# A change to a kernel

A Trainium2 kernel in raw Bass. Each change is traced through the code before it is run; then its result is given, and at the end why.

## The inputs

From the reference program:

~~~python
D_MODEL = 1024
BATCH = 1
SEQ = 256
DEPTH = 2
N_MEM = 256
D_MIX = D_MODEL
CONV_HEADS = 4
CONV_DIM = D_MIX // 4
CONV_WIDTH = 3
REC_HEADS = 4
REC_DIM = D_MIX // 2
REC_HEAD_DIM = REC_DIM // REC_HEADS
REC_EXPAND = 128
REC_FDIM = REC_HEADS * REC_EXPAND
CHUNK = 64
POOL_DIM = D_MIX - CONV_DIM - REC_DIM
POOL_WINDOWS = (2, 4, 8, 16)
POOL_GROUP = POOL_DIM // len(POOL_WINDOWS)
D_IN = 3 * CONV_DIM + 2 * REC_FDIM + 2 * REC_DIM + POOL_DIM
CA_HEADS = 4
CA_HEAD_DIM = D_MODEL // CA_HEADS
D_FF = 2816
ALPHA = (2.0 * DEPTH) ** 0.25
BETA = (8.0 * DEPTH) ** -0.25
LN_EPS = 1e-5
RMS_EPS = 1e-6
GRID_W = 64
CTX_LEN = 256
N_MIXERS = 2
N_HEADS = 8
N_KV_HEADS = 2
HEAD_DIM = D_MODEL // N_HEADS
KV_REP = N_HEADS // N_KV_HEADS
QKV_DIM = (N_HEADS + 2 * N_KV_HEADS) * HEAD_DIM
Q_BLOCK = 128
WINDOW = 128
ROPE_THETA = 10000.0
NEG_INF = -1e30
N_WINDOW_LAYERS = DEPTH // N_MIXERS
PEER_HEADS = 8
PEER_TOPK = 16
N_KEYS = 128
N_EXPERTS = N_KEYS * N_KEYS
PEER_QDIM = 256
def setup_inputs(seed=0):
    out = dict(first_inputs(seed))
    for name, value in second_inputs(seed + 1).items():
        if name != "x":
            out[name + "_2"] = value
    return out
def setup_inputs(seed=0):
    import zlib
    import numpy as np
    out = dict(_drawn_inputs(seed))
    spreads = {}
    factors = {'rec_norm_g': 8.0,
     'pool_scale': 7.025,
     'norm1_gain_2': 8.0,
     'norm2_gain_2': 4.326,
     'q_norm_gain_2': 8.0,
     'k_norm_gain_2': 8.0,
     'attn_sinks_2': 8.0}
    for name, (base, spread) in spreads.items():
        noise = np.random.default_rng([zlib.crc32(name.encode()), seed]).standard_normal(out[name].shape)
        drawn = base * np.exp(spread * noise) if base else spread * noise
        out[name] = __import__('jax').numpy.asarray(drawn.astype(out[name].dtype))
    for name, factor in factors.items():
        out[name] = (out[name] * factor).astype(out[name].dtype)
    return out
~~~

## The kernel

This version passes the check below. Parts that the changes do not touch are left out, as marked.

~~~python
from contextlib import ExitStack, contextmanager
import numpy as np
import concourse.bass as bass
from concourse import mybir
F32 = mybir.dt.float32
BF16 = mybir.dt.bfloat16
U32 = mybir.dt.uint32
U8 = mybir.dt.uint8
ALU = mybir.AluOpType
ACT = mybir.ActivationFunctionType
AX = mybir.AxisListType.X
P = 128
D = 1024
KT = D // P
T = 256
NB = T // P
L = 2
FT = 2816 // P
# ... lines 19 to 24 left out
CA_SCALE = 256.0 ** -0.5
# ... lines 26 to 29 left out
N_KEYS = 128
N_EXPERTS = N_KEYS * N_KEYS
PEER_H = 8
TOPK = 16
SLOTS = PEER_H * TOPK
# ... lines 35 to 43 left out
GR = 8
FT_STEP = 4
FT_TURNS = (FT - 2) // FT_STEP
# ... lines 47 to 52 stand in the diff
LEVEL_DOTS = 3
LATE_DOTS = SLOTS - FF_SLOTS - EARLY_DOTS - 8 * LEVEL_DOTS
MIX_SUMS = 8, 16, 16
assert sum(MIX_SUMS) + FF_SLOTS == SLOTS
# ... lines 57 to 61 left out
    at, out = 0, {}
# ... lines 63 to 68 left out
    def __init__(self, eng, refills=()):
        self.eng, self.refills, self.loops, self.count = eng, refills, [], {}
    def begin(self, name):
        return 0 if name in self.refills else AHEAD.get(name, 0)
    def now(self, sem, back=0):
        v = self.count.setdefault(sem.name, self.begin(sem.name)) - back
        for reg, per in self.loops:
            if per.get(sem.name):
                v = reg * per[sem.name] + v
        return v
    def skip(self, sem, by):
        self.count[sem.name] = self.count.get(sem.name, self.begin(sem.name)) + by
    def next(self, sem, by=1):
        self.skip(sem, by)
        return self.now(sem)
    def adds(self, sem, by=1):
        self.skip(sem, by)
        return by
# ... lines 87 to 97 left out
def program(nc, a, out):
    with ExitStack() as ctx:
        def sems(names):
            return [ctx.enter_context(nc.semaphore(n)) for n in names.split()]
        (consts_in, window_in, vecs_in, masks_in, x_in, mem_in, ctx_in, subk_in) = sems(
            "consts_in window_in vecs_in masks_in x_in mem_in ctx_in subk_in")
        (chunk_done, gate_done, up_done, down_done) = sems(
            "chunk_done gate_done up_done down_done")
# ... lines 106 to 119 left out
        (c_silu, c_rows_in, c_rows_silu, ada_used, ada_taken, ada_done, mods_done) = sems(
            "c_silu c_rows_in c_rows_silu ada_used ada_taken ada_done mods_done")
        (sq2_done, ms2_done, std2_done, norm2_done, mod2_done) = sems(
            "sq2_done ms2_done std2_done norm2_done mod2_done")
        (qkv_taken, qk_sq_done, qk_ms_done, qk_std_done, rot_done, rot_taken, roped) = sems(
# ... lines 125 to 138 stand in the diff
        def sb(name, cols, dt=F32):
            return ctx.enter_context(nc.sbuf_tensor(name, [P, cols], dt))
        def view(tile, at, *dims):
            n = int(np.prod(dims))
            names = [f"d{i}" for i in range(len(dims))]
            if len(dims) == 1:
                return tile[:, at:at + n]
            return tile[:, at:at + n].rearrange(f"p ({' '.join(names)}) -> p {' '.join(names)}",
                                                **dict(zip(names[1:], dims[1:])))
        x_t = view(sb("x_t", KT * T), 0, KT, T)
        mem_tile = sb("mem_t", KT * T)
        mem_t = view(mem_tile, 0, KT, T)
# ... lines 151 to 158 stand in the diff
        vals = view(vals_tile, 0, 4, GROUPS * P)
        cc, n_consts = columns(CONSTS)
# ... lines 161 to 166 left out
        cur = sb("cur", n_first)
        second = sb("second", n_second)
        subk = view(sb("subk", L * 2 * N_KEYS), 0, L, 2, N_KEYS)
# ... lines 170 to 175 stand in the diff
        wts = sb("wts", SLOTS)
        stage = sb("stage", TURN_SLOTS)
        c_rows = fw[:, 0, 0:2, :]
        ada_unread = fw[:, 1, 0, :]
        ada_cols = view(dots, 0, FIRST_ADA, 2)
        zeros = sb("zeros", 512, BF16)
        iota_b = sb("iota_b", TOPK, BF16)
        eps = sb("eps", 2)
        cond = sb("cond", 2 * KT)
        std = sb("std", T)
        stats = sb("stats", 64)
        lbs = sb("lbs", 32)
        arena = sb("arena", 19044)
# ... lines 189 to 191 left out
        ident, mean_d, rot = const("ident"), const("mean_d"), const("rot")
        cos, sin, restart, iota = const("cos"), const("sin"), const("restart"), const("iota")
        rcount = const("rcount", 2, T)
        def vec(tile, where, name, i=0, n=1):
# ... lines 196 to 218 left out
        silu = view(arena, 17444, 2, T)
        hidden = view(arena, 17956, 2, T)
# ... lines 221 to 233 stand in the diff
        pt = view(arena, 9216, 4, REP * P)
        o_t = view(arena, 11264, HEADS, T)
        pq_t = view(arena, 4096, 16, T)
        cand = view(arena, 8192, PEER_H, TOPK * TOPK)
        top_v = view(arena, 12288, 2 * PEER_H, TOPK)
        top_iu = arena[:, 12544:12800].bitcast(U32).rearrange("p (j k) -> p j k", k=TOPK)
        cand2 = view(arena, 12800, PEER_H, TOPK * TOPK)
# ... lines 241 to 249 stand in the diff
        ps_c = ctx.enter_context(nc.psum_tensor("ps_c", [P, 512], F32))
        ps_d = ctx.enter_context(nc.psum_tensor("ps_d", [P, 512], F32))
        acc_t = view(ps_a, 0, KT, T)
        block = ctx.enter_context(nc.Block())
        @block.sync
        def _(eng):
            sp = Lane(eng, ("chunk_done", "gate_done", "up_done", "down_done"))
# ... lines 257 to 310 left out
            chunk_loads(a["second_w"], LAYER_1 + ADA_CHUNKS + 8, 4)
            eng.wait_ge(chunk_done, sp.now(chunk_done))
# ... lines 313 to 319 stand in the diff
        def _(eng):
            po = Lane(eng, ("row_used",))
            G = nc.gpsimd
            def pause():
                eng.sem_inc(pool_pause, 1)
            def gather(table, where, at=0, n=SLOTS):
# ... lines 326 to 341 left out
            for j in range(FIRST_ADA):
                if j >= GR:
                    eng.wait_ge(ada_used, j - GR + 1)
                eng.dma_start(rows[:, j % GR, :], a["ada_rows"][j]).then_inc(ada_in[j % GR], 16)
            eng.wait_ge(ada_used, FIRST_ADA)
# ... lines 347 to 368 stand in the diff
            mm = nc.tensor.matmul
            def chunk(s):
# ... lines 371 to 380 left out
            def fm_group(c, bank, src, act_ready=None):
# ... lines 382 to 389 left out
            def tm_group(c, bank, src):
                w = [chunk((c + t) % WR) for t in range(2)]
                for b in range(NB):
                    for k in range(KT):
                        ins = mm(bank[:, b * T:(b + 1) * T], src[:, k, b * P:(b + 1) * P],
                                 w[k // 4][:, (k % 4) * T:(k % 4 + 1) * T], start=k == 0, stop=k == KT - 1)
                        if b == NB - 1 and k in (3, 7):
                            ins.then_inc(chunk_done, pe.adds(chunk_done))
# ... lines 398 to 419 left out
            def rms():
                mean_of(sq2, ps_c[:, 0:T], mean_d, sq2_done, 4).then_inc(ms2_done, pe.adds(ms2_done))
# ... lines 422 to 486 left out
            def peer_scores(l):
# ... lines 488 to 490 left out
                for b in range(NB):
                    for g in range(PQ_CHUNKS // WR):
# ... lines 493 to 501 left out
                        for t in range(WR):
# ... lines 503 to 507 left out
                            ins.then_inc(chunk_done, pe.adds(chunk_done))
                    eng.wait_ge(pq_taken, pe.next(pq_taken, 2))
                    if b:
                        eng.wait_ge(tm_taken, pe.next(tm_taken))
                    for j in range(2 * PEER_H):
                        ins = mm(ps_a[:, j * N_KEYS:(j + 1) * N_KEYS], pq_t[:, j, b * P:(b + 1) * P],
# ... lines 514 to 519 stand in the diff
                    for b in range(NB):
                        ins = nc.tensor.transpose(acc_t[:, k, b * P:(b + 1) * P], h_tm[:, b, k * P:(k + 1) * P], ident)
                ins.then_inc(po_tm_done, pe.adds(po_tm_done))
            eng.sem_inc(chunk_done, AHEAD["chunk_done"])
            eng.sem_inc(gate_done, AHEAD["gate_done"])
            eng.sem_inc(up_done, AHEAD["up_done"])
# ... lines 526 to 677 left out
            for l in range(L):
                rms()
                if l == 0:
                    finish()
                    eng.wait_ge(x_final, pe.next(x_final, KT))
                qkv([0, 1, 2, 3, 4], True)
                if l == 1:
                    eng.wait_ge(window_in, 16)
# ... lines 686 to 717 stand in the diff
                        scale=D / P, bias=eps[:, 1:2]).then_inc(qk_std_done, ac.adds(qk_std_done))
                for n, g in enumerate(groups):
                    bank = ps_b[:, (g % 2) * 512:(g % 2 + 1) * 512]
                    gain = second[:, sc_["q_gain" if g < 4 else "k_gain"][0] + l:][:, 0:1]
                    eng.wait_ge(chunk_done, ac.next(chunk_done, 2))
                    act(view(arena, 9216 + 512 * g, 512), bank, ACT.Square).then_inc(qk_sq_done, ac.adds(qk_sq_done))
                    act(view(arena, 4096 + 512 * g, 512), bank, ACT.Copy, scale=gain).then_inc(
                        qkv_taken, ac.adds(qkv_taken))
                    if n:
                        deviation(groups[n - 1])
# ... lines 728 to 734 stand in the diff
                    eng.wait_ge(s_max, ac.next(s_max))
                    if sink:
                        act(stats[:, 16:20], stats[:, 12:16], ACT.Exp).then_inc(sink_exp, ac.adds(sink_exp))
                    for r in range(REP):
                        ins = act(probs[u % 2][:, r, 0:n], ps_a[:, r * 512:r * 512 + n], ACT.Exp, scale=SCALE,
                                  bias=stats[:, 4 + r:5 + r], accum_out=stats[:, 8 + r:9 + r])
# ... lines 741 to 755 left out
            def peer_scores(src, l, who):
                ac.skip(chunk_done, WO_CHUNKS)
                rms(src, l, 1, who, x_added)
                for b in range(NB):
                    for g in range(PQ_CHUNKS // WR):
                        if b and g == 2:
# ... lines 762 to 765 left out
                            ins.then_inc(tm_taken, ac.adds(tm_taken))
                        eng.wait_ge(chunk_done, ac.next(chunk_done, WR))
                        act(pq_t[:, WR * g:WR * (g + 1), b * P:(b + 1) * P],
# ... lines 769 to 783 stand in the diff
                        eng.wait_ge(chunk_done, ac.next(chunk_done, WR))
                        act(ada_row[0:2, half, :], ps_b[0:2, half * 512:(half + 1) * 512], ACT.Copy).then_inc(
                            ada_taken, ac.adds(ada_taken))
            def peer_gelu():
                eng.wait_ge(dots_done, ac.next(dots_done))
                act(wts[:, :], dots[:, :], ACT.Gelu_apprx_tanh).then_inc(gelu_done, ac.adds(gelu_done))
# ... lines 790 to 836 left out
            with ac.loop(L, chunk_done=MIX_CHUNKS, up_done=2 * FT, silu_done=2 * FT, hidden_done=2 * FT,
# ... lines 838 to 888 left out
                for b in range(NB):
                    eng.wait_ge(cmax_done, ac.next(cmax_done))
                    for h in range(CA_H):
                        ins = act(ca_e[b][:, h, :], ps_a[:, b * 1024 + h * T:b * 1024 + (h + 1) * T], ACT.Exp,
                                  scale=CA_SCALE, bias=stats[:, 24 + 4 * b + h:25 + 4 * b + h],
                                  accum_out=stats[:, 32 + 4 * b + h:33 + 4 * b + h])
# ... lines 895 to 910 left out
            for l in range(L):
                if l == 0:
                    eng.wait_ge(h_done, ac.now(h_done))
# ... lines 914 to 931 stand in the diff
            V = nc.vector
            def bcast(ap, *shape):
                return ap.to_broadcast([P, *shape])
# ... lines 935 to 958 left out
            def rms(src):
                eng.wait_ge(std2_done, ve.next(std2_done))
                V.reciprocal(std[:, :], std[:, :]).then_inc(dve_step, ve.adds(dve_step))
                eng.wait_ge(dve_step, ve.now(dve_step))
                for j in range(4):
                    V.tensor_tensor(h2[:, 2 * j:2 * j + 2, :], src[:, 2 * j:2 * j + 2, :],
                                                         bcast(std[:, :].unsqueeze(1), 2, T), ALU.mult).then_inc(
                                                             norm2_done, ve.adds(norm2_done))
# ... lines 967 to 1024 left out
            def gated_add(x, ps, l, part, who, added, ready=None):
                for k in range(KT):
                    if ready is not None and k % 2 == 0:
                        eng.wait_ge(ready, ve.next(ready, 2))
                    V.scalar_tensor_tensor(x[:, k, :], ps[:, k, :], mods[:, l, 24 * part + 16 + k, who:who + 1],
                                           x[:, k, :], ALU.mult, ALU.add).then_inc(added, ve.adds(added))
            def best_step(step, values, left, top, at):
                if step == 2:
                    return V.match_replace(left, top[:, 0:8], values, LOWEST)
                src, best = (values, slice(0, 8)) if step < 2 else (left, slice(8, 16))
                if step in (0, 3):
# ... lines 1036 to 1074 stand in the diff
                elif part == 1:
                    for c in range(2):
                        V.tensor_tensor(flat[c], bcast(place[c][:, s0:s1].unsqueeze(2), s1 - s0, TOPK),
                                        bcast(iota_b[:, :].unsqueeze(1), s1 - s0, TOPK),
                                        ALU.is_equal).then_inc(dve_step, ve.adds(dve_step))
                elif part == 2:
                    for c in range(2):
                        V.tensor_tensor(matches[c], matches[c], bcast(ids[:, h0:h1, c, :].unsqueeze(2), n, TOPK, TOPK),
                                        ALU.mult).then_inc(dve_step, ve.adds(dve_step))
# ... lines 1084 to 1089 stand in the diff
                    eng.wait_ge(dve_step, ve.now(dve_step))
                    V.tensor_tensor(sel[3][:, s0:s1], sel[2][:, s0:s1], sel[1][:, s0:s1], ALU.add).then_inc(
# ... lines 1092 to 1122 stand in the diff
                eng.wait_ge(row_used, ve.now(row_used, 1))
                V.scalar_tensor_tensor(acc[s % 2], rows[:, s, :], 1.0, h, ALU.mult, ALU.mult,
                                       accum_out=out).then_inc(row_used, ve.adds(row_used))
# ... lines 1126 to 1133 left out
            def some_slots(summing, h, at, n, acc):
                for q in range(at, at + n):
                    if summing:
                        sum_slot(q % GR, wts[:, q:q + 1], acc, q < 2)
                    else:
                        dot_slot(q % GR, h, dots[:, q:q + 1], acc)
            def turn_begin(summing, i, at):
                eng.wait_ge(dve_step, ve.now(dve_step))
                if summing:
                    eng.wait_ge(row_used, ve.now(row_used))
                    V.tensor_copy(stage[:, :], wts[:, bass.ds(i * TURN_SLOTS + at, TURN_SLOTS)]).then_inc(
                        dve_step, ve.adds(dve_step))
                    eng.wait_ge(dve_step, ve.now(dve_step))
            def turn_slots(summing, h, at, n, acc):
                for q in range(at, at + n):
                    if summing:
                        sum_slot(q % GR, stage[:, q:q + 1], acc)
                    else:
                        dot_slot(q % GR, h, stage[:, q:q + 1], acc)
            def turn_end(summing, i, at):
                if not summing:
                    eng.wait_ge(row_used, ve.now(row_used))
                    V.tensor_copy(dots[:, bass.ds(i * TURN_SLOTS + at, TURN_SLOTS)], stage[:, :]).then_inc(
                        dve_step, ve.adds(dve_step))
            def phase_end(summing, out, acc):
# ... lines 1159 to 1162 left out
                else:
                    eng.wait_ge(dve_step, ve.now(dve_step))
                    V.tensor_copy(dots[:, 0:1], dots[:, 0:1]).then_inc(dots_done, ve.adds(dots_done))
            def weigh(gate):
                eng.wait_ge(gelu_done, ve.next(gelu_done))
# ... lines 1168 to 1237 stand in the diff
            V.memset(eps[:, 1:2], RMS_EPS).then_inc(eps_set, ve.adds(eps_set))
            eng.sem_inc(row_used, AHEAD["row_used"])
            eng.sem_inc(hidden_done, AHEAD["hidden_done"])
# ... lines 1241 to 1517 left out
            for l in range(L):
# ... lines 1519 to 1523 left out
                qk_norm(range(5), True, T)
                attention([0, 1, 2, 3], l == 1)
                project_out(x_t, l, 0)
# ... lines 1527 to 1537 stand in the diff
    t = np.arange(T)
    c = {"ident": np.eye(P), "mean_d": np.full((P, P), 1.0 / D)}
    rot = np.zeros((P, P))
# ... lines 1541 to 1546 left out
    half = P // 2
# ... lines 1548 to 1552 left out
    count = np.stack([np.minimum(t + 1, w) for w in (2, 4, 8, 16)]).astype(np.float32)
# ... lines 1554 to 1564 left out
def laid_out(x):
# ... lines 1566 to 1575 left out
    def act(v):
        return v.T.reshape(KT, P, T).transpose(1, 0, 2)
# ... lines 1578 to 1602 left out
    rows = lambda v: np.broadcast_to(v.reshape(1, -1), (P, v.size))
# ... lines 1604 to 1607 left out
    return dict(consts=consts, masks=masks, window=window, vecs1=np.concatenate(vecs1, 1),
                vecs2=np.concatenate([parts[n].reshape(P, -1) for n in SECOND], 1),
                x_t=act(x["x"][0]), mem_t=act(x["mem"][0]), ctx_t=act(x["ctx_2"][0]), ffn=np.concatenate(ffn),
                mix_w=np.concatenate(mixw), second_w=np.concatenate(secw),
# ... lines 1612 to 1618 stand in the diff
    nc = bacc.Bacc("TRN2", target_bir_lowering=False, num_devices=1)
    arrays, args = {}, {}
    for name, v in laid_out({n: np.asarray(v) for n, v in inputs.items()}).items():
# ... lines 1622 to 1629 left out
~~~

## The check

Each version is built for the chip and then run in the instruction-level simulator with its race detector on. The run must end, and the outputs must be finite and agree with the reference within bounds. A version can fail by a data race, a semaphore race, a deadlock, NaN or inf, wrong values, a read of memory that it has not written, or a refusal by the build. The simulator fills memory that was never written with NaN and refuses most reads of bytes that still belong to an earlier tile. The race detector takes semaphore waits and drains, with what follows from them, as order. Queue order serves between TensorE's matmuls and transposes, except in the row-tile case below; on another engine it does not order a compute instruction's write after an earlier compute instruction's read, whatever the distance. It also counts as data races, when nothing orders them, two engines on one PSUM bank and 32-partition quadrant, reads included; two matmuls from different row tiles of one tiling mode into one bank and quadrant; and two Pool instructions in which different Q7 cores both read or both write the same 16 partitions, the cores being counted from each operand's start partition. A wait on an engine's compute instruction covers its earlier compute instructions. Most reads of SBUF or PSUM bytes last written under another tensor's name are refused, padding included.

## Change 1, to the kernel above

~~~diff
--- before.py
+++ after.py
@@ -47,6 +47,16 @@
 TURN_SLOTS = 2 * GR
 FT_SLOTS = TURN_SLOTS // FT_STEP
 EARLY_TILES = 10
+PAIRS = 7
+DIAGS = 3
+N_PAIRS = NB * SLOTS
+PEER_PARTS = ((0, 0, 2, (0,) * 15),
+              (0, 2, 4, (0, 0, 1) * 5),
+              (0, 4, 8, (1,) * 5 + (1, 0) * 5),
+              (1, 0, 8, (2,) * 5 + (1,) * 10))
+CTX_RMS, CTX_MEAN, CTX_STD, CTX_NORM, CTX_MOD = (SLOTS + s for s in (12, 16, 20, 24, 26))
+CTX_QKV, CTX_TAKE, CTX_STATS, CTX_DEV, CTX_KEYS = (SLOTS + s for s in (30, 34, 38, 42, 46))
+ADD_FIRST = SLOTS + 6
 HEAD_SLOTS = GR
 FF_SLOTS = HEAD_SLOTS + TURN_SLOTS * FT_TURNS
 EARLY_DOTS = 8
@@ -125,14 +135,17 @@
             "qkv_taken qk_sq_done qk_ms_done qk_std_done rot_done rot_taken roped")
         (s_done, s_max, sink_exp, s_exp, s_prob, pt_done, pt_taken, pv_done, pv_taken, x_added) = sems(
             "s_done s_max sink_exp s_exp s_prob pt_done pt_taken pv_done pv_taken x_added")
-        (tm_done, tm_taken, pq_taken, sc_done, sc_taken, keys_used, top_ready, top_exp, idx_done) = sems(
-            "tm_done tm_taken pq_taken sc_done sc_taken keys_used top_ready top_exp idx_done")
+        (tm_done, tm_taken, pq_taken, sc_done, sc_taken, top_ready, top_exp, idx_done) = sems(
+            "tm_done tm_taken pq_taken sc_done sc_taken top_ready top_exp idx_done")
         (idx_now_done, row_used, dots_done, gelu_done, pout_done, po_tm_done, x_final) = sems(
             "idx_now_done row_used dots_done gelu_done pout_done po_tm_done x_final")
+        (pair_used, dot_done, slot_gelu, diag_done, block_done) = sems(
+            "pair_used dot_done slot_gelu diag_done block_done")
         (pool_pause, dve_pause, dve_step, stored) = sems(
             "pool_pause dve_pause dve_step stored")
         weights_in = sems(" ".join(f"weights_{s}" for s in range(WR)))
         rows_in = sems(" ".join(f"rows_{s}" for s in range(GR)))
+        pairs_in = sems(" ".join(f"pairs_{s}" for s in range(PAIRS)))
         ff_in = [sems(f"{part}_in_0 {part}_in_1") for part in ("gate", "up", "down")]
         ada_in = sems(" ".join(f"ada_in_{s}" for s in range(GR)))
         ff_done = [gate_done, up_done, down_done]
@@ -151,8 +164,10 @@
         window = view(mem_tile, 0, NB, T)
         ctx_t = view(sb("ctx_t", KT * T), 0, KT, T)
         h_tm = view(sb("h_tm", NB * D), 0, NB, D)
-        rows = view(sb("rows", GR * D), 0, GR, D)
-        fw = view(sb("fw", 2 * 3 * D), 0, 2, 3, D)
+        ring = sb("ring", PAIRS * 2 * D)
+        rows = view(ring, 0, GR, D)
+        fw = view(ring, GR * D, 2, 3, D)
+        pairs = view(ring, 0, PAIRS, 2, D)
         wring = view(sb("wring", WR * D), 0, WR, D)
         keys_t = view(sb("keys_t", GROUPS * 2 * T), 0, GROUPS, 2 * T)
         vals_tile = sb("vals", 4 * T)
@@ -170,6 +185,7 @@
         mods = view(sb("mods", L * 48 * 2), 0, L, 48, 2)
         gains = view(sb("gains", L * 2 * 8 * 2), 0, L, 2, 8, 2)
         idx = view(sb("idx", NB * SLOTS, U32), 0, NB, SLOTS)
+        idx_v = vals_tile[:, 2 * T:3 * T].bitcast(U32).rearrange("p (b s) -> p b s", s=SLOTS)
         idx_now = view(sb("idx_now", 2 * GR, U32), 0, 2, GR)
         gates = view(sb("gates", NB * SLOTS), 0, NB, SLOTS)
         dots = sb("dots", SLOTS)
@@ -221,13 +237,14 @@
         sq2 = view(arena, 0, KT, T)
         probs = [view(arena, at, REP, 2 * T) for at in (0, 13312)]
         over_sum = [view(arena, 15360 + 512 * i, REP, P) for i in range(2)]
-        pscore = view(arena, 0, 2 * PEER_H, N_KEYS)
+        pscore = [view(arena, 2048 * b, 2 * PEER_H, N_KEYS) for b in range(NB)]
         h2 = view(arena, 2048, KT, T)
         top_i = arena[:, 10240:10368].bitcast(BF16).rearrange("p (j k) -> p j k", k=TOPK)
         place = [arena[:, 10368 + 64 * c:10432 + 64 * c].bitcast(BF16) for c in range(2)]
         top_sc = [view(arena, 10496 + 128 * b, PEER_H, TOPK) for b in range(NB)]
         sel = [view(arena, 10752 + 128 * i, SLOTS) for i in range(4)]
         pos_u = arena[:, 11520:11904].bitcast(U32)
+        diags = view(arena, 11904, DIAGS, P)
         qk_raw = view(arena, 4096, 10, T)
         qk_n = view(arena, 6656, 10, T)
         qk_r = view(arena, 9216, 10, T)
@@ -241,9 +258,7 @@
         onehot = [arena[:, at:at + D].bitcast(BF16).rearrange("p (h k a) -> p h k a", k=TOPK, a=TOPK)
                   for at in (8192, 12800)]
         pscore2 = view(arena, 14848, 2 * PEER_H, N_KEYS)
-        acc_second = [view(arena, 16896 + D * i, D) for i in range(2)]
-        list_now = [arena[:, 4096:5120], arena[:, 5120:6144], arena[:, 6144:6208],
-                    arena[:, 6208:6272].bitcast(U32)]
+        products = [view(arena, 16896 + D * i, D) for i in range(2)]
         ada_row = view(arena, 16896, 2, 512)
         ps_a = ctx.enter_context(nc.psum_tensor("ps_a", [P, 2048], F32))
         ps_b = ctx.enter_context(nc.psum_tensor("ps_b", [P, 1024], F32))
@@ -313,7 +328,7 @@
             eng.dma_start(window, a["window"]).then_inc(window_in, 16)
             chunk_loads(a["second_w"], LAYER_1 + ADA_CHUNKS, SECOND_CHUNKS)
             chunk_loads(a["second_w"], LAYER_1 + ADA_CHUNKS + PQ_AT, PQ_CHUNKS)
-            eng.wait_ge(x_final, sp.next(x_final, 3 * KT))
+            eng.wait_ge(x_final, sp.next(x_final, KT + L * NB * KT))
             eng.dma_start(out, x_t).then_inc(stored, 16)
             eng.wait_ge(stored, 16)
         @block.gpsimd
@@ -347,22 +362,28 @@
             pause()
             slots = dict(row_used=2 * SLOTS, idx_now_done=4 * SLOTS // (2 * GR),
                          **{f"rows_{s}": 64 * SLOTS // (2 * GR) for s in range(GR)})
+            rows_of_tables = a["peer_uv"].rearrange("n (c d) -> (n c) d", c=2)
             with po.loop(L, idx_done=1, **slots) as l:
                 eng.wait_ge(idx_done, po.next(idx_done))
                 pause()
-                where = idx[:, bass.ds(l, 1), :].rearrange("p a s -> p (a s)")
-                gather(a["peer_u"], where)
-                gather(a["peer_v"], where)
-            with po.loop(L, idx_done=3, **{k: 2 * v for k, v in slots.items()}):
-                for half in range(2):
-                    eng.wait_ge(idx_done, po.next(idx_done))
-                    pause()
-                    gather(a["peer_u"], idx[:, 0, :], half * (SLOTS // 2), SLOTS // 2)
-                gather(a["peer_v"], idx[:, 0, :])
-                eng.wait_ge(idx_done, po.next(idx_done))
-                pause()
-                gather(a["peer_u"], idx[:, 1, :])
-                gather(a["peer_v"], idx[:, 1, :])
+                gather(rows_of_tables, idx[:, bass.ds(l, 1), :].rearrange("p a s -> p (a s)"))
+                gather(rows_of_tables, idx_v[:, bass.ds(l, 1), :].rearrange("p a s -> p (a s)"))
+            eng.wait_ge(row_used, po.now(row_used))
+            for done in ff_done:
+                eng.wait_ge(done, po.next(done, L * 2 * FT))
+            for l in range(L):
+                for n in range(N_PAIRS):
+                    b, s = n // SLOTS, n % SLOTS
+                    if (b, s) in [(part[0], part[1] * TOPK) for part in PEER_PARTS]:
+                        eng.wait_ge(idx_done, po.next(idx_done))
+                        pause()
+                    if l or n >= PAIRS:
+                        eng.wait_ge(pair_used, po.next(pair_used))
+                    slot = (l * N_PAIRS + n) % PAIRS
+                    G.indirect_dma_start(
+                        pairs[:, slot, :, :].rearrange("p c d -> p (c d)"), None, a["peer_uv"],
+                        bass.IndirectOffsetOnAxis(ap=idx[:, b, s:s + 1], axis=0)).then_inc(
+                            pairs_in[slot], po.adds(pairs_in[slot], 16))
         @block.tensor
         def _(eng):
             pe = Lane(eng)
@@ -514,6 +535,34 @@
                                  subk[:, l, j % 2, :], start=True, stop=True)
                     ins.then_inc(sc_done, pe.adds(sc_done))
                 eng.wait_ge(sc_taken, pe.next(sc_taken))
+            def weighted_sums(l):
+                def ctx_piece(n):
+                    if n == CTX_MEAN:
+                        rms()
+                    elif n == CTX_QKV:
+                        fm_group(8, ps_b[:, 0:512], h2, mod_ready)
+                        tm_group(2, ps_b[:, 512:1024], h2)
+                    elif n == CTX_STATS:
+                        eng.wait_ge(qk_sq_done, pe.next(qk_sq_done))
+                        mm(ps_d[:, :], mean_d, view(arena, 9216 + 512 * 4, 512), start=True, stop=True).then_inc(
+                            qk_ms_done, pe.adds(qk_ms_done))
+                        eng.wait_ge(qkv_taken, pe.next(qkv_taken, 2))
+                        pe.skip(qk_std_done, 1)
+                for n in range(N_PAIRS):
+                    b = n // SLOTS
+                    if n % SLOTS == 0:
+                        for j in range(2):
+                            mm(ps_a[:, b * D + j * 512:b * D + (j + 1) * 512], zeros[:, 0:P], zeros[:, :], start=True,
+                               stop=False, skip_group_check=True)
+                    at = l * N_PAIRS + n
+                    eng.wait_ge(diag_done, pe.next(diag_done))
+                    for k in range(KT):
+                        ins = mm(ps_a[:, b * D + k * P:b * D + (k + 1) * P], pairs[:, at % PAIRS, 1, k * P:(k + 1) * P],
+                                 diags[:, at % DIAGS, :], start=False, stop=n % SLOTS == SLOTS - 1,
+                                 skip_group_check=True)
+                    ins.then_inc(pair_used, pe.adds(pair_used))
+                    if l == 0:
+                        ctx_piece(n)
             def finish():
                 eng.wait_ge(pout_done, pe.next(pout_done, NB))
                 for k in range(KT):
@@ -686,32 +735,36 @@
                 attention([0, 1, 2, 3], l == 1)
                 project_out()
                 peer_scores(l)
+                weighted_sums(l)
                 if l == 0:
-                    rms()
-                    qkv([4], False)
                     eng.wait_ge(roped, pe.next(roped))
-                finish()
         @block.scalar
         def _(eng):
             ac = Lane(eng)
             def act(out, in_, func, **k):
                 return nc.scalar.activation(out, in_, func, **k)
-            def rms(src, l, part, who, ready=None):
+            def squares(src, ready=None):
                 for j in range(4):
                     if ready is not None:
                         eng.wait_ge(ready, ac.next(ready, 2))
                     act(
                         sq2[:, 2 * j:2 * j + 2, :], src[:, 2 * j:2 * j + 2, :], ACT.Square).then_inc(
                             sq2_done, ac.adds(sq2_done))
+            def deviation():
                 eng.wait_ge(ms2_done, ac.next(ms2_done))
                 act(std[:, :], ps_c[:, 0:T], ACT.Sqrt, bias=eps[:, 1:2]).then_inc(std2_done, ac.adds(std2_done))
+            def modulate(l, part, who):
                 for k in range(KT):
                     if k % 2 == 0:
                         eng.wait_ge(norm2_done, ac.next(norm2_done))
                     act(h2[:, k, :], h2[:, k, :], ACT.Identity, scale=gains[:, l, part, k, who:who + 1],
                                             bias=mods[:, l, 24 * part + k, who:who + 1]).then_inc(
                                                 mod2_done, ac.adds(mod2_done))
-            def qkv(l, groups, first_block):
+            def rms(src, l, part, who, ready=None):
+                squares(src, ready)
+                deviation()
+                modulate(l, part, who)
+            def qkv(l, groups, first_block, deviations=True):
                 def deviation(g):
                     eng.wait_ge(qk_ms_done, ac.next(qk_ms_done))
                     act(view(arena, 9216 + 512 * g, 512), ps_a[:, (g % 2) * 512:(g % 2 + 1) * 512], ACT.Sqrt,
@@ -728,7 +781,8 @@
                 eng.wait_ge(chunk_done, ac.next(chunk_done, 2))
                 act(view(vals_tile, first_block * T, 512), ps_b[:, 512:1024], ACT.Copy).then_inc(
                     qkv_taken, ac.adds(qkv_taken))
-                deviation(groups[-1])
+                if deviations:
+                    deviation(groups[-1])
             def attention(blocks, sink):
                 n, units = len(blocks) * P, NB * GROUPS
                 def exps(u):
@@ -769,15 +823,41 @@
                             ps_b[:, (g % 2) * 512:(g % 2 + 1) * 512].rearrange("p (j t) -> p j t", t=P),
                             ACT.Copy).then_inc(pq_taken, ac.adds(pq_taken))
                     eng.wait_ge(sc_done, ac.next(sc_done))
-                    if b:
-                        eng.wait_ge(keys_used, ac.next(keys_used))
                     for j in range(4):
-                        ins = act(pscore[:, 4 * j:4 * j + 4, :], ps_a[:, j * 512:(j + 1) * 512], ACT.Copy)
+                        ins = act(pscore[b][:, 4 * j:4 * j + 4, :], ps_a[:, j * 512:(j + 1) * 512], ACT.Copy)
                     ins.then_inc(sc_taken, ac.adds(sc_taken))
-                ac.skip(keys_used, 1)
-            def top_exps(b):
+            def top_exps(b, h0=0, h1=PEER_H):
                 eng.wait_ge(top_ready, ac.next(top_ready))
-                act(top_sc[b], top_sc[b], ACT.Exp).then_inc(top_exp, ac.adds(top_exp))
+                act(top_sc[b][:, h0:h1, :], top_sc[b][:, h0:h1, :], ACT.Exp).then_inc(top_exp, ac.adds(top_exp))
+            def weighted_sums(l):
+                def gelus(n0, n1):
+                    for n in range(n0, n1):
+                        eng.wait_ge(dot_done, ac.next(dot_done))
+                        act(wts[:, n % SLOTS:n % SLOTS + 1], dots[:, n % SLOTS:n % SLOTS + 1],
+                            ACT.Gelu_apprx_tanh).then_inc(slot_gelu, ac.adds(slot_gelu))
+                        if l == 0:
+                            ctx_piece(n)
+                def ctx_piece(n):
+                    if n == CTX_RMS:
+                        eng.wait_ge(x_final, ac.now(x_final))
+                        squares(ctx_t)
+                    elif n == CTX_STD:
+                        deviation()
+                    elif n == CTX_MOD:
+                        modulate(1, 0, 1)
+                    elif n == CTX_TAKE:
+                        qkv(1, [4], 0, False)
+                    elif n == CTX_DEV:
+                        eng.wait_ge(qk_ms_done, ac.next(qk_ms_done))
+                        act(view(arena, 9216 + 512 * 4, 512), ps_d[:, :], ACT.Sqrt, scale=D / P,
+                            bias=eps[:, 1:2]).then_inc(qk_std_done, ac.adds(qk_std_done))
+                at = 0
+                for b, h0, h1, after in PEER_PARTS:
+                    gelus(at, at + sum(after[:10]))
+                    top_exps(b, h0, h1)
+                    gelus(at + sum(after[:10]), at + sum(after))
+                    at += sum(after)
+                gelus(at, N_PAIRS)
             def ada(n):
                 with ac.loop(n // (2 * WR), chunk_done=2 * WR, ada_taken=2):
                     for half in range(2):
@@ -914,18 +994,12 @@
                     rms(x_t, 0, 0, 0)
                     ac.skip(x_final, KT)
                 else:
+                    ac.skip(x_final, KT)
                     rms(x_t, l, 0, 0, x_final)
                 qkv(l, range(5), 2)
                 attention([0, 1, 2, 3], l == 1)
                 peer_scores(x_t, l, 0)
-                top_exps(0)
-                peer_gelu()
-                top_exps(1)
-                if l == 0:
-                    eng.wait_ge(x_final, ac.now(x_final))
-                    rms(ctx_t, 1, 0, 1)
-                    qkv(1, [4], 0)
-                peer_gelu()
+                weighted_sums(l)
         @block.vector
         def _(eng):
             ve = Lane(eng, ("down_done",))
@@ -1036,39 +1110,34 @@
                     return V.max(top[:, best], src)
                 return V.max_index(at[:, best], top[:, best], src)
             places = pos_u[:, 0:SLOTS].rearrange("p (h k) -> p h k", k=TOPK)
-            key_lists = (pscore, pscore2, top_v, top_iu)
+            key_lists = [(pscore[b], pscore2, top_v, top_iu) for b in range(NB)]
             sum_lists = [(cand, cand2, top_sc[b], places) for b in range(NB)]
             def sums_of_best(h0, h1):
                 eng.wait_ge(dve_step, ve.now(dve_step))
-                ins = V.tensor_copy(top_i[:, 2 * h0:2 * h1, :], top_iu[:, 2 * h0:2 * h1, :])
-                if h1 == PEER_H:
-                    ins.then_inc(keys_used, ve.adds(keys_used))
-                else:
-                    ins.then_inc(dve_step, ve.adds(dve_step))
+                V.tensor_copy(top_i[:, 2 * h0:2 * h1, :], top_iu[:, 2 * h0:2 * h1, :]).then_inc(
+                    dve_step, ve.adds(dve_step))
                 halves = top_v.rearrange("p (h c) a -> p h c a", c=2)
                 V.tensor_tensor(cand[:, h0:h1, :].rearrange("p h (a b) -> p h a b", b=TOPK),
                                 bcast(halves[:, h0:h1, 0, :].unsqueeze(3), h1 - h0, TOPK, TOPK),
                                 bcast(halves[:, h0:h1, 1, :].unsqueeze(2), h1 - h0, TOPK, TOPK),
                                 ALU.add).then_inc(dve_step, ve.adds(dve_step))
-                eng.wait_ge(keys_used, ve.now(keys_used))
             ID_PARTS = 5
-            def expert_ids(l, b, part, h0=0, h1=PEER_H):
+            def expert_ids(l, b, part, h0=0, h1=PEER_H, split=False):
                 n, s0, s1 = h1 - h0, h0 * TOPK, h1 * TOPK
                 ids = top_i.rearrange("p (h c) a -> p h c a", c=2)
                 matches = [o[:, h0:h1] for o in onehot]
                 flat = [o.rearrange("p h k a -> p (h k) a") for o in matches]
                 eng.wait_ge(dve_step, ve.now(dve_step))
                 if part == 0:
-                    if h1 == PEER_H:
-                        V.tensor_copy(stats[:, 0:8], top_sc[b][:, :, 0]).then_inc(dve_step, ve.adds(dve_step))
+                    V.tensor_copy(stats[:, h0:h1], top_sc[b][:, h0:h1, 0]).then_inc(dve_step, ve.adds(dve_step))
                     V.tensor_scalar(pos_u[:, SLOTS + s0:SLOTS + s1], pos_u[:, s0:s1], 4, None,
                                     ALU.logical_shift_right).then_inc(dve_step, ve.adds(dve_step))
                     V.tensor_scalar(pos_u[:, 2 * SLOTS + s0:2 * SLOTS + s1], pos_u[:, s0:s1], 15, None,
                                     ALU.bitwise_and).then_inc(dve_step, ve.adds(dve_step))
                     eng.wait_ge(dve_step, ve.now(dve_step))
-                    if h1 == PEER_H:
-                        V.tensor_tensor(top_sc[b], top_sc[b], bcast(stats[:, 0:8].unsqueeze(2), PEER_H, TOPK),
-                                        ALU.subtract).then_inc(top_ready, ve.adds(top_ready))
+                    V.tensor_tensor(top_sc[b][:, h0:h1, :], top_sc[b][:, h0:h1, :],
+                                    bcast(stats[:, h0:h1].unsqueeze(2), n, TOPK),
+                                    ALU.subtract).then_inc(top_ready, ve.adds(top_ready))
                     for c in range(2):
                         V.tensor_copy(place[c][:, s0:s1], pos_u[:, (1 + c) * SLOTS + s0:(1 + c) * SLOTS + s1]).then_inc(
                             dve_step, ve.adds(dve_step))
@@ -1084,6 +1153,18 @@
                 elif part == 3:
                     for c in range(2):
                         V.tensor_reduce(sel[c][:, s0:s1], flat[c], AX, ALU.add).then_inc(dve_step, ve.adds(dve_step))
+                elif split:
+                    V.tensor_scalar(sel[2][:, s0:s1], sel[0][:, s0:s1], 2.0 * N_KEYS, 2.0 * l * N_EXPERTS, ALU.mult,
+                                    ALU.add).then_inc(dve_step, ve.adds(dve_step))
+                    eng.wait_ge(dve_step, ve.now(dve_step))
+                    V.scalar_tensor_tensor(sel[3][:, s0:s1], sel[1][:, s0:s1], 2.0, sel[2][:, s0:s1], ALU.mult,
+                                           ALU.add).then_inc(dve_step, ve.adds(dve_step))
+                    eng.wait_ge(dve_step, ve.now(dve_step))
+                    V.tensor_scalar(sel[2][:, s0:s1], sel[3][:, s0:s1], 1.0, None, ALU.add).then_inc(
+                        dve_step, ve.adds(dve_step))
+                    V.tensor_copy(idx[:, b, s0:s1], sel[3][:, s0:s1]).then_inc(dve_step, ve.adds(dve_step))
+                    eng.wait_ge(dve_step, ve.now(dve_step))
+                    V.tensor_copy(idx_v[:, b, s0:s1], sel[2][:, s0:s1]).then_inc(idx_done, ve.adds(idx_done))
                 else:
                     V.tensor_scalar(sel[2][:, s0:s1], sel[0][:, s0:s1], float(N_KEYS), float(l * N_EXPERTS), ALU.mult,
                                     ALU.add).then_inc(dve_step, ve.adds(dve_step))
@@ -1092,31 +1173,32 @@
                         dve_step, ve.adds(dve_step))
                     eng.wait_ge(dve_step, ve.now(dve_step))
                     V.tensor_copy(idx[:, b, s0:s1], sel[3][:, s0:s1]).then_inc(idx_done, ve.adds(idx_done))
-            def search_keys(step, h0, h1):
+            def search_keys(step, b, h0, h1):
                 eng.wait_ge(dve_step, ve.now(dve_step))
                 for j in range(2 * h0, 2 * h1):
-                    best_step(step, *(v[:, j, :] for v in key_lists)).then_inc(dve_step, ve.adds(dve_step))
+                    best_step(step, *(v[:, j, :] for v in key_lists[b])).then_inc(dve_step, ve.adds(dve_step))
             def search_sums(step, b, h0, h1):
                 eng.wait_ge(dve_step, ve.now(dve_step))
                 for h in range(h0, h1):
                     best_step(step, *(v[:, h, :] for v in sum_lists[b])).then_inc(dve_step, ve.adds(dve_step))
-            def top_experts(l, b, h1=PEER_H):
+            def top_experts(l, b):
                 eng.wait_ge(sc_taken, ve.next(sc_taken))
                 for step in range(5):
-                    search_keys(step, 0, h1)
-                sums_of_best(0, h1)
+                    search_keys(step, b, 0, PEER_H)
+                sums_of_best(0, PEER_H)
                 for step in range(5):
-                    search_sums(step, b, 0, h1)
+                    search_sums(step, b, 0, PEER_H)
                 for part in range(ID_PARTS):
-                    expert_ids(l, b, part, 0, h1)
-            def gate_experts(b):
-                gate = gates[:, b, :].rearrange("p (h k) -> p h k", k=TOPK)
+                    expert_ids(l, b, part, split=True)
+            def gate_experts(b, h0=0, h1=PEER_H):
+                gate = gates[:, b, :].rearrange("p (h k) -> p h k", k=TOPK)[:, h0:h1, :]
+                total, over = stats[:, 8 + h0:8 + h1], stats[:, 16 + h0:16 + h1]
                 eng.wait_ge(top_exp, ve.next(top_exp))
-                V.tensor_reduce(stats[:, 8:16], top_sc[b], AX, ALU.add).then_inc(dve_step, ve.adds(dve_step))
-                eng.wait_ge(dve_step, ve.now(dve_step))
-                V.reciprocal(stats[:, 16:24], stats[:, 8:16]).then_inc(dve_step, ve.adds(dve_step))
-                eng.wait_ge(dve_step, ve.now(dve_step))
-                V.tensor_tensor(gate, top_sc[b], bcast(stats[:, 16:24].unsqueeze(2), PEER_H, TOPK),
+                V.tensor_reduce(total, top_sc[b][:, h0:h1, :], AX, ALU.add).then_inc(dve_step, ve.adds(dve_step))
+                eng.wait_ge(dve_step, ve.now(dve_step))
+                V.reciprocal(over, total).then_inc(dve_step, ve.adds(dve_step))
+                eng.wait_ge(dve_step, ve.now(dve_step))
+                V.tensor_tensor(gate, top_sc[b][:, h0:h1, :], bcast(over.unsqueeze(2), h1 - h0, TOPK),
                                 ALU.mult).then_inc(dve_step, ve.adds(dve_step))
             def dot_slot(s, h, out, acc):
                 eng.wait_ge(rows_in[s], ve.next(rows_in[s], 16))
@@ -1168,70 +1250,67 @@
                 V.tensor_tensor(wts[:, :], wts[:, :], gate, ALU.mult).then_inc(dve_step, ve.adds(dve_step))
                 eng.wait_ge(dve_step, ve.now(dve_step))
             per_turn = dict(row_used=TURN_SLOTS, dve_step=1, **{f"rows_{s}": 16 * TURN_SLOTS // GR for s in range(GR)})
-            def plain_turns(summing, b, at):
-                with ve.loop((SLOTS - at) // TURN_SLOTS, **per_turn) as i:
-                    turn_begin(summing, i, at)
-                    turn_slots(summing, h_tm[:, b, :], 0, TURN_SLOTS, acc_second)
-                    turn_end(summing, i, at)
-            def search_turns(summing, h, at, lists, count, size):
-                n, width = 4, (size, size, TOPK, TOPK)
-                with ve.loop(count // n, **per_turn | dict(dve_step=4 + 5 * n)) as i:
-                    turn_begin(summing, i, at)
-                    now = [t[:, 0:n * w].rearrange("p (j k) -> p j k", j=n) for t, w in zip(list_now, width)]
-                    V.tensor_copy(now[0], lists[0][:, bass.ds(i * n, n), :]).then_inc(dve_step, ve.adds(dve_step))
+            def gated_add_block(l, b):
+                for k in range(KT):
+                    tokens = x_t[:, k, b * P:(b + 1) * P]
+                    V.scalar_tensor_tensor(tokens, ps_a[:, b * D + k * P:b * D + (k + 1) * P],
+                                           mods[:, l, 40 + k, 0:1], tokens, ALU.mult, ALU.add).then_inc(
+                                               x_final, ve.adds(x_final))
+            def weighted_sums(l):
+                def dot(n):
+                    at = l * N_PAIRS + n
+                    arrived = pairs_in[at % PAIRS]
+                    eng.wait_ge(arrived, ve.next(arrived, 16))
+                    if at >= 2:
+                        eng.wait_ge(dot_done, ve.now(dot_done, 1))
+                    V.scalar_tensor_tensor(products[n % 2], pairs[:, at % PAIRS, 0, :], 1.0, h_tm[:, n // SLOTS, :],
+                                           ALU.mult, ALU.mult, accum_out=dots[:, n % SLOTS:n % SLOTS + 1]).then_inc(
+                                               dot_done, ve.adds(dot_done))
+                def diag(n):
+                    at, s = l * N_PAIRS + n, n % SLOTS
+                    eng.wait_ge(slot_gelu, ve.next(slot_gelu))
+                    if at >= DIAGS:
+                        eng.wait_ge(pair_used, ve.next(pair_used))
+                    V.tensor_scalar(diags[:, at % DIAGS, :], ident, wts[:, s:s + 1], gates[:, n // SLOTS, s:s + 1],
+                                    ALU.mult, ALU.mult).then_inc(diag_done, ve.adds(diag_done))
+                def slots(n0, n1):
+                    for n in range(n0, n1):
+                        dot(n)
+                        if n:
+                            diag(n - 1)
+                        if l == 0 and n == CTX_NORM:
+                            rms(ctx_t)
+                        if l == 0 and n == CTX_KEYS:
+                            ve.skip(chunk_done, 4)
+                            qk_norm([4], False, 0)
+                        if n == ADD_FIRST:
+                            eng.wait_ge(pair_used, ve.now(pair_used, -(DIAGS - (ADD_FIRST - SLOTS))))
+                            gated_add_block(l, 0)
+                at = 0
+                for b, h0, h1, after in PEER_PARTS:
+                    if h0 == 0:
+                        eng.wait_ge(sc_taken, ve.next(sc_taken))
                     for step in range(5):
-                        eng.wait_ge(dve_step, ve.now(dve_step))
-                        eng.sem_inc(dve_pause, 1)
-                        for q in range(n):
-                            best_step(step, *(t[:, q, :] for t in now)).then_inc(dve_step, ve.adds(dve_step))
-                        turn_slots(summing, h, 3 * step, 3 if step < 4 else TURN_SLOTS - 12, acc_second)
-                    eng.wait_ge(dve_step, ve.now(dve_step))
-                    for t, from_now in zip(lists[2:], now[2:]):
-                        V.tensor_copy(t[:, bass.ds(i * n, n), :], from_now).then_inc(dve_step, ve.adds(dve_step))
-                    turn_end(summing, i, at)
-                return at + TURN_SLOTS * (count // n)
-            def first_block_peer(l):
-                h, h0 = h_tm[:, 0, :], PEER_H // 2
-                for step in range(5):
-                    search_keys(step, h0, PEER_H)
-                sums_of_best(h0, PEER_H)
-                eng.wait_ge(tm_taken, ve.next(tm_taken))
-                for step in range(5):
-                    search_sums(step, 0, h0, PEER_H)
-                    some_slots(False, h, 2 * step, 2, acc_second)
-                for part in range(ID_PARTS):
-                    expert_ids(l, 0, part, h0, PEER_H)
-                    some_slots(False, h, 10 + part, 1, acc_second)
-                some_slots(False, h, 15, 1, acc_second)
-                eng.wait_ge(sc_taken, ve.next(sc_taken))
-                done = search_turns(False, h, TURN_SLOTS, key_lists, 2 * PEER_H, N_KEYS)
-                gate_experts(0)
-                plain_turns(False, 0, done)
-                phase_end(False, h, acc_second)
-                sums_of_best(0, PEER_H)
-                weigh(gates[:, 0, :])
-                some_slots(True, h, 0, TURN_SLOTS, acc_second)
-                done = search_turns(True, h, TURN_SLOTS, sum_lists[1], PEER_H, TOPK * TOPK)
-                eng.wait_ge(row_used, ve.now(row_used))
-                for part in range(ID_PARTS):
-                    expert_ids(l, 1, part)
-                    some_slots(True, h, done + 3 * part, 3 if part < 4 else TURN_SLOTS - 12, acc_second)
-                plain_turns(True, 0, done + TURN_SLOTS)
-                gate_experts(1)
-                phase_end(True, h, acc_second)
-            def second_block_peer(l):
-                h = h_tm[:, 1, :]
-                if l == 0:
-                    rms(ctx_t)
-                plain_turns(False, 1, 0)
-                phase_end(False, h, acc_second)
-                if l == 0:
-                    ve.skip(chunk_done, 4)
-                    qk_norm([4], False, 0)
-                weigh(gates[:, 1, :])
-                some_slots(True, h, 0, TURN_SLOTS, acc_second)
-                plain_turns(True, 1, TURN_SLOTS)
-                phase_end(True, h, acc_second)
+                        search_keys(step, b, h0, h1)
+                        slots(at, at + after[step])
+                        at += after[step]
+                    sums_of_best(h0, h1)
+                    for step in range(5):
+                        search_sums(step, b, h0, h1)
+                        slots(at, at + after[5 + step])
+                        at += after[5 + step]
+                    for part in range(ID_PARTS):
+                        expert_ids(l, b, part, h0, h1)
+                        slots(at, at + after[10 + part])
+                        at += after[10 + part]
+                    gate_experts(b, h0, h1)
+                    eng.wait_ge(dve_step, ve.now(dve_step))
+                    if (b, h0) == (0, 0):
+                        eng.wait_ge(tm_taken, ve.next(tm_taken))
+                slots(at, N_PAIRS)
+                diag(N_PAIRS - 1)
+                eng.wait_ge(pair_used, ve.now(pair_used, -DIAGS))
+                gated_add_block(l, 1)
             V.memset(zeros[:, :], 0.0).then_inc(zeros_set, ve.adds(zeros_set))
             V.memset(eps[:, 0:1], LN_EPS).then_inc(dve_step, ve.adds(dve_step))
             eng.wait_ge(dve_step, ve.now(dve_step))
@@ -1527,11 +1606,7 @@
                 eng.wait_ge(x_added, ve.now(x_added))
                 rms(x_t)
                 ve.skip(chunk_done, NB * PQ_CHUNKS)
-                top_experts(l, 0, PEER_H // 2)
-                first_block_peer(l)
-                second_block_peer(l)
-                eng.wait_ge(po_tm_done, ve.next(po_tm_done))
-                gated_add(x_t, acc_t, l, 1, 0, x_final)
+                weighted_sums(l)
                 eng.wait_ge(x_final, ve.now(x_final))
 DVE_STEPS = 74
 def shape_constants():
@@ -1612,7 +1687,7 @@
                 ada_rows=row_chunks(x["ada_w_2"][0][:, FIRST_ADA * P:]),
                 c_rows=np.broadcast_to(np.stack([x["c_2"][0], x["c_ctx_2"]]), (P, 2, D)),
                 subk=x["peer_sub_keys_2"].transpose(3, 0, 1, 2),
-                peer_u=x["peer_u_2"].reshape(-1, D), peer_v=x["peer_v_2"].reshape(-1, D))
+                peer_uv=np.concatenate([x["peer_u_2"], x["peer_v_2"]], 2).reshape(-1, 2 * D))
 def kernel(**inputs):
     import concourse.bacc as bacc
     from concourse.bass_utils import run_bass_kernel_spmd
~~~

### Trace

1. Hunks in order.
- Constants: PAIRS 7, DIAGS 3, PEER_PARTS, CTX_* points, ADD_FIRST 134.
- Semaphores: keys_used goes; pair_used, dot_done, slot_gelu, diag_done, block_done and pairs_in[7] come.
- `ring` replaces separate rows and fw; `idx_v` lies in vals_tile 512:768.
- Two pscore buffers; diags at arena 11904; products replace acc_second; list_now goes.
- Sync waits for x_final by KT + L*NB*KT.
- Pool: the first loop gathers from the interleaved table by idx and idx_v; then 512 pair gathers.
- PE: weighted_sums into ps_a, context pieces into ps_c, ps_b, ps_d.
- ACT: rms split in three, pscore[b], per-slot gelus.
- DVE: changed step counts, split ids, dots, diagonals, blockwise adds.
- Host: peer_uv.

2. Space. `ring` is 7*2*1024 = 14336 columns, and rows 8192 plus fw 6144 is the same 14336. Aliases share the tensor name. diags covers 11904:12288, between the end of pos_u (11520+384) and top_v. No growth.

3. Can a pair gather overwrite a row still in use? `po` starts row_used at 0 while DVE adds AHEAD, so `po.now(row_used)` may leave the last rows uncovered. Before the first pair gather comes `eng.wait_ge(idx_done, po.next(idx_done))` for (0,0). That increment comes from a DVE instruction after all the old row work, and a wait covers the engine's earlier instructions. For fw, Pool waits on ff_done by L*2*FT = 88 past AHEAD; ACT's loop has up_done=2*FT per trip, which agrees for up. The gate and down increments are left out.

4. Table arithmetic. Row 2n of "(n c) d" is u and 2n+1 is v. Split part 4 computes 256*sel0 + 2*l*16384, adds 2*sel1, then 1 more. Everything stays below 65536, exact in fp32. sel[2] is rewritten after a dve_step wait following its read. idx_done sits on the last copy and covers the idx copy. The tail uses n unscaled with the 2*D-wide table: right.

5. Step counts. top_experts gains three dve_step increments (sums_of_best one, split part two). Does `DVE_STEPS = 74` go stale? One search_keys pass alone makes 5*16 = 80, more than 74, so top_experts cannot be inside that count. Its call sites are left out.

6. idx_v bytes. ACT writes vals_tile 512:1024 in qkv with first_block 2 at the second stack's layer 0. Pool's idx_v reads feed gathers that DVE consumed, and the chain to ACT runs through later DVE work. Other early users of vals_tile are left out.

7. pscore[1] at 2048:4096 overlaps h2. ACT writes it after sc_done of b=1, which follows PE's reads of h2 for both blocks. pscore[0] is separate, so DVE may search it meanwhile; dropping keys_used loses nothing. PE's ps_a is reused only after sc_taken, so the zero matmuls are clear of ACT reads.

8. Pair ring. Pool: at=7 waits pair_used 1 (pair 0); at=256 waits 250, so pair 249, the previous user of slot 256%7, is done. pair_used is on PE's last matmul. That matmul follows diag, gelu and dot, so DVE's read of the same slot is covered too.

9. Diagonals. DVE at=3 waits 1; at=255 waits 253; at=256 waits 254, covering pair 253 of the same slot. At n=134 diag(133) has left the count at 131; the back argument is -(3-6)=3, giving 128: all of block 0. At the end 253+3 = 256. In layer 1: 387-3 = 384 and 509+3 = 512. All exact.

10. Interleaving. `after` totals are 0, 5, 10, 20. In part 1 ACT does three gelus, top_exps, two more; DVE gives three dots, top_ready in id part 0, then two. In part 3 ACT does 15, exps, 5; DVE the same. Gates for slots 0..31 come before part 1's diagonals; slots 32..34 use part 1's gates. Pool needs idx for 32 and 64, both published before those dots. tm_taken is awaited before the first dot and needs only PE, ACT and Sync's weight loads. No cycle.

11. Same-engine hazards on DVE. products: `dot_done` now minus 1 means dot at-2 is done. dots[n%128] is rewritten after slot_gelu for its old value was awaited. ACT's rewrite of wts waits on dot_done(n), later than the old diagonal's read. stats 0:8: the subtract signals top_ready, ACT's exp awaits it, and gate_experts awaits top_exp. sel[3] read by the idx copy precedes dve_step increments awaited before part 3 writes it. onehot for heads 2:4 covers 8448:8704, cand of head 1, already finished.

12. Accumulation. A zero matmul with start clears and writes each of the two banks; later ones use start=False and add, as the Trainium skill's PSUM page says of has_written. Eight k blocks share the two banks without another start. The product is v.T times a diagonal: features in partitions, tokens in columns, as gated_add_block reads. PE is in banks 2 and 3 while DVE reads banks 0 and 1: no bank collision.

13. Context pieces. Points: squares 140, PE mean 144, ACT std 148, DVE norm 152, ACT modulate 154, PE projections 158, ACT take 162, PE stats 166, ACT deviation 170, DVE keys 174. Each waits on an earlier point, and the lag between engines is a few slots, so none waits on a later one. All expert searches end by slot 35, so sq2, h2, arena 6144:6656, 8704:9216 and 11264:11776 are free; the last stops below diags. ps_d is written whole before ACT reads it. fm_group's bank ps_b[0:512] matches g=4. WR is 4 by `pq_t[:, WR * g:...]`, so slots 8%4 and 2 are consecutive; the body of chunk is left out.

14. x_final. ACT holds 8 after layer 0's start, skips to 16, then waits 18, 20, 22, 24: block 1's adds by pairs of k, with block 0 complete. PE touches ps_a in layer 1 only after sq2 from those waits, so DVE's last reads are ordered. Sync's 8+32 = 40 equals DVE's total.

15. idx in layer 1 is overwritten after DVE awaited all layer-0 pairs_in completions, so the DMAs have read it. Two [P,1] fp32 scalars in tensor_scalar share a dtype: legal.

16. Weighing. No fault appears in the printed lines. The riskiest new access is PE reading the pair ring while Pool refills it; `eng.wait_ge(pair_used, po.next(pair_used))` closes it. Residual risk lies in hidden users of vals_tile and the hidden ff_done totals. The forecast is a pass.

Verdict before the run: it passes the check (chance of passing: 77 in 100).

### Result

The version passed the check. It also gave the right result on a Trainium2 chip.

## Why change 1 passed

A near version produced NaN or inf:

~~~text
NonfiniteError: dt.float32@x_t_set:[[2048, 128], [1, 512]]_acted has 8128 nonfinite elements, 12.40234375%
~~~

From that version to this one:

~~~diff
--- before.py
+++ after.py
@@ -1282,4 +1282,5 @@
                             rms(ctx_t)
                         if l == 0 and n == CTX_KEYS:
+                            ve.skip(chunk_done, 4)
                             qk_norm([4], False, 0)
                         if n == ADD_FIRST:
~~~

The easiest break is DVE's private count of `chunk_done`. The change moves the context keys into the slot loop, where PE runs `fm_group(8, ...)` and `tm_group(2, ...)`. ACT counts their four increments as two `ac.next(chunk_done, 2)`. DVE does not wait for these chunks itself, so `ve.skip(chunk_done, 4)` before `qk_norm([4], False, 0)` must add them to its count.

The deciding rule comes from the code: `Lane.now` builds each wait value from that engine's own count, so an uncounted increment makes every later wait four too low.

The near version differs only in this skip. Its message names 8128 nonfinite elements, 12.40234375% of 65536, in an ACT result from 512 columns of `x_t`. That shape fits `squares(src, ready)`. The likely path is layer 1's `project_out(x_t, l, 0)`: its `gated_add` takes values from `ps_a` before the projection has finished, and spoils `x_t`. The body of `project_out` is left out, and the message names neither the layer nor the early read, so that path and the origin of the nonfinite values are inferred, not shown. With the skip present, DVE's waits again match PE's increments. The old code had the same skip in `second_block_peer`, and the change carries it over.

The trace in hindsight. The forecast was right. Steps 8, 9, 10, 12 and 14 decided it: pair slots, diagonal counts, the interleaving, the banks and `x_final`. Recounted, their numbers hold: 250 for at=256, 128 and 384 for block 0, 256 and 512 at the ends, 35 interleaved slots, 40 for sync. Step 13 followed the context handshakes but never tested the `ve.skip(chunk_done, 4)`, on which the near version broke, so that risk was not closed. Steps 3, 5, 6 and 13 rested partly on left-out lines: the gate and down increments, the call sites of `top_experts`, users of `vals_tile` and the body of `chunk`. The pass settles these doubts for this version.

To carry over. When a piece of work is moved within a lane that keeps its own semaphore counts, recount on every engine the increments that it skips without waiting, up to that engine's next wait on the same semaphore.
